# Rebalanced tail of a batched row-dot softmax: engine split of the seventh trip, load sizes and column split of the last trip, partial maxima, and placement of the constant column

A Trainium2 kernel in Tile, reviewed for correctness before it was run.

## The reference

~~~python
import numpy as np
def setup_inputs():
    B, N, D = 8, 4096, 512
    return {
        "x": np.random.randn(B, N, D).astype(np.float32),
        "y": np.random.randn(B, N, D).astype(np.float32),
    }
def reference(x, y):
    gram = np.matmul(x, y.transpose(0, 2, 1))
    diag = np.diagonal(gram, axis1=1, axis2=2)
    diag = diag - diag.max(axis=-1, keepdims=True)
    exp = np.exp(diag)
    return (exp / exp.sum(axis=-1, keepdims=True)).astype(np.float32)
import numpy as _np_drawn
_drawn = setup_inputs
def setup_inputs():
    _np_drawn.random.seed(257031952)
    return _drawn()
~~~

## The kernel before

This version passed the check below.

~~~python
from contextlib import ExitStack
import concourse.bass as bass
import concourse.tile as tile
from concourse import bass_utils, mybir
from concourse import bass_isa
from concourse._compat import with_exitstack
@with_exitstack
def kernel_body(
    ctx: ExitStack,
    tc: tile.TileContext,
    x: bass.AP,
    y: bass.AP,
    out: bass.AP,
):
    nc = tc.nc
    ctx.enter_context(tc.manual_schedule())
    f32 = mybir.dt.float32
    Alu = mybir.AluOpType
    Act = mybir.ActivationFunctionType
    X = mybir.AxisListType.X
    B, N, D = x.shape
    P = nc.NUM_PARTITIONS
    G = 32
    Q = P // G
    C = N // G
    R = 32
    H = R // 2
    K = 6
    W = 2
    F = H + 1
    L = 9
    E = 16
    V = D // 2
    S = B // Q * (C // R)
    xv = x.rearrange("(s b) (j c) d -> s (b j) c d", b=Q, j=G)
    yv = y.rearrange("(s b) (j c) d -> s (b j) c d", b=Q, j=G)
    ov = out.rearrange("(s b) (j c) -> s (b j) c", b=Q, j=G)
    big = ctx.enter_context(tc.tile_pool(name="big", bufs=1))
    small = ctx.enter_context(tc.tile_pool(name="small", bufs=1))
    xflat = [big.tile([P, R * D + E], f32, name=f"xs{i}") for i in range(2)]
    yflat = big.tile([P, R * D + E], f32, name="ys")
    xs = [t[:, : R * D].rearrange("p (r d) -> p r d", d=D) for t in xflat]
    ys = yflat[:, : R * D].rearrange("p (r d) -> p r d", d=D)
    side = big.tile([P, K, D], f32, name="side")
    diag = [small.tile([P, C + 2 * i], f32, name=f"diag{i}") for i in range(B // Q)]
    res = [small.tile([P, C], f32, name=f"res{i}") for i in range(B // Q)]
    def columns(t, r0, n):
        c0 = t % (C // R) * R + r0
        return slice(c0, c0 + n)
    def rows(t, r0, n):
        return xs[t % 2][:, r0 : r0 + n, :]
    def dots_of(t, r0, n):
        return diag[t * R // C][:, columns(t, r0, n)]
    def load_x(t, r0, n):
        nc.sync.dma_start(out=rows(t, r0, n), in_=xv[t * R // C, :, columns(t, r0, n), :])
    def load_y(t, r0, n):
        nc.sync.dma_start(out=ys[:, r0 : r0 + n, :], in_=yv[t * R // C, :, columns(t, r0, n), :])
    def products(t, r0, n, yt):
        xt = rows(t, r0, n)
        nc.vector.tensor_tensor(out=xt, in0=xt, in1=yt, op=Alu.mult)
    def sums(t, r0, n):
        nc.vector.tensor_reduce(out=dots_of(t, r0, n), in_=rows(t, r0, n), axis=X, op=Alu.add)
    def sums_act(t, r0, n):
        for r in range(r0, r0 + n):
            row = xs[t % 2][:, r, :]
            nc.scalar.activation(out=row, in_=row, func=Act.Copy, accum_out=dots_of(t, r, 1))
    def dot(xt, yt, out):
        nc.vector.scalar_tensor_tensor(
            out=xt, in0=xt, scalar=1.0, in1=yt, op0=Alu.mult, op1=Alu.mult, accum_out=out
        )
    def dots(t, r0, n):
        for r in range(r0, r0 + n):
            dot(xs[t % 2][:, r, :], ys[:, r, :], dots_of(t, r, 1))
    def over_quadrant(name, column, op, negate=False):
        got = small.tile([P, 1], f32, name=name)
        nc.vector.tensor_reduce(
            out=got, in_=column.to_broadcast([P, G]), axis=X, op=op, negate=negate, apply_transpose=True
        )
        return got
    def largest(out, d):
        nc.vector.tensor_reduce(out=out, in_=d, axis=X, op=Alu.max)
    def exps(i, d):
        mxp = small.tile([P, 1], f32, name=f"mxp{i}")
        largest(mxp, d)
        nmx = over_quadrant(f"nmx{i}", mxp, Alu.max, negate=True)
        sump = small.tile([P, 1], f32, name=f"sump{i}")
        nc.scalar.activation(out=res[i], in_=diag[i][:, :C], func=Act.Exp, bias=nmx, scale=1.0, accum_out=sump)
        return sump
    def normalize(i, sump):
        total = over_quadrant(f"sum{i}", sump, Alu.add)
        rc = small.tile([P, 1], f32, name=f"rc{i}")
        nc.vector.reciprocal(out=rc, in_=total)
        nc.vector.tensor_single_scalar(out=res[i], in_=res[i], scalar=rc, op=Alu.mult)
    nc.scalar.preload_act_table(Act.Exp)
    nc.vector.addr_align(128, offset=0, max_nops=0)
    nc.scalar.addr_align(128, offset=0, max_nops=0)
    nc.sync.drain()
    nc.sync.drain()
    for t in range(S - 2):
        load_x(t, 0, R)
        load_y(t, 0, R)
        nc.scalar.activation(out=side, in_=ys[:, R - K :, :], func=Act.Copy)
        if t == C // R:
            normalize(0, sump)
        products(t, 0, R - K, ys[:, : R - K, :])
        products(t, R - K, K, side)
        sums(t, 0, R - W)
        sums_act(t, R - W, W)
        if t == C // R - 1:
            sump = exps(0, diag[0])
    t = S - 2
    load_x(t, 0, R)
    load_y(t, 0, R)
    spare = rows(t + 1, R - L, L)
    nc.scalar.activation(out=spare, in_=ys[:, F - L : F, :], func=Act.Copy)
    products(t, 0, F - L, ys[:, : F - L, :])
    products(t, F - L, L, spare)
    products(t, F, R - F, ys[:, F:, :])
    sums(t, R - W, W)
    sums_act(t, 0, R - W)
    largest(diag[1][:, C + 1 :], diag[1][:, : C - 2 * R])
    t += 1
    nc.gpsimd.memset(yflat[:, R * D :], 1.0)
    chained = xflat[t % 2][:, R * D : R * D + 1]
    late = R * D - V
    upto = {load_x: 0, load_y: 0}
    done = 0
    for load, n in (
        (load_x, H - 1), (load_y, F), (load_x, 8), (load_y, 9), (load_x, 6), (load_y, 3), (load_y, 1)
    ):
        load(t, upto[load], n)
        upto[load] += n
        both = min(upto.values())
        dots(t, done, both - done)
        done = both
        if done == F:
            largest(diag[1][:, C : C + 1], diag[1][:, C - 2 * R : C - R + H])
    first = (R - 3) * D
    xt = xflat[t % 2]
    xrow = xv[t * R // C].rearrange("p c d -> p (c d)")
    end = ((t % (C // R)) + 1) * R * D
    nc.sync.dma_start(out=xt[:, first : late], in_=xrow[:, end - R * D + first : end - V])
    dots(t, done, 1)
    load_y(t, R - 2, 1)
    dots(t, R - 2, 1)
    load_y(t, R - 1, 1)
    dot(xt[:, late - V : late], yflat[:, late - V : late], chained)
    nc.sync.dma_start(out=xt[:, late : R * D], in_=xrow[:, end - V : end])
    dot(xt[:, late : R * D + 1], yflat[:, late : R * D + 1], dots_of(t, R - 1, 1))
    met = small.tile([P, C - R], f32, name="met")
    nc.scalar.activation(out=met, in_=diag[1][:, : C - R], func=Act.Copy)
    for p, n in ((0, H), (H, H), (2 * H, H), (3 * H, H), (4 * H, 2 * H), (6 * H, 2 * H)):
        nc.sync.dma_start(out=ov[0, p : p + n, :], in_=res[0][p : p + n, :])
    normalize(1, exps(1, diag[1][:, C - R + H :]))
    nc.scalar.dma_start(out=ov[1], in_=res[1])
_INS = ['x', 'y']
_OUTS = [((8, 4096), 'float32')]
def kernel(**inputs):
    import numpy as _np
    import concourse.bacc as _bacc
    import concourse.tile as _tile
    from concourse import mybir as _mybir
    from concourse.bass_utils import run_bass_kernel_spmd as _run
    nc = _bacc.Bacc("TRN2", target_bir_lowering=False, num_devices=1)
    arrays, args = {}, []
    for name in _INS:
        a = _np.ascontiguousarray(inputs[name])
        if a.dtype.kind in "iu":
            a = a.astype(_np.int64)
        arrays[f"in_{name}_dram"] = a
        args.append(nc.dram_tensor(f"in_{name}_dram", a.shape, _mybir.dt.from_np(a.dtype), kind="ExternalInput").ap())
    for i, (shape, dtype) in enumerate(_OUTS):
        dt = _mybir.dt.from_np(_np.dtype(dtype))
        args.append(nc.dram_tensor(f"out_{i}_dram", shape, dt, kind="ExternalOutput").ap())
    with _tile.TileContext(nc) as tc:
        kernel_body(tc, *args)
    r = _run(nc, [arrays], core_ids=[0])
    got = tuple(r.results[0][f"out_{i}_dram"] for i in range(len(_OUTS)))
    return got[0]
~~~

## The change

The kernel computes row dots of x and y and a softmax over 4096 of them per batch. This version shortens the tail. ScalarE takes all row sums of the seventh trip. The last row is split 192/320 instead of 256/256, and the last trip's first two x loads become 12 and 11 rows, so the second ends where the borrowed `spare` rows begin. One running maximum over columns 0 to 111 replaces two partial ones, and the constant 1.0 column is set once at the start by VectorE.

~~~diff
--- before.py
+++ after.py
@@ -29,9 +29,10 @@
     W = 2
     F = H + 1
     L = 9
     E = 16
-    V = D // 2
+    V = 5 * D // 8
+    U = D - V
     S = B // Q * (C // R)
     xv = x.rearrange("(s b) (j c) d -> s (b j) c d", b=Q, j=G)
     yv = y.rearrange("(s b) (j c) d -> s (b j) c d", b=Q, j=G)
     ov = out.rearrange("(s b) (j c) -> s (b j) c", b=Q, j=G)
@@ -93,8 +94,9 @@
         nc.vector.tensor_single_scalar(out=res[i], in_=res[i], scalar=rc, op=Alu.mult)
     nc.scalar.preload_act_table(Act.Exp)
     nc.vector.addr_align(128, offset=0, max_nops=0)
     nc.scalar.addr_align(128, offset=0, max_nops=0)
+    nc.vector.memset(yflat[:, R * D : R * D + 1], 1.0)
     nc.sync.drain()
     nc.sync.drain()
     for t in range(S - 2):
         load_x(t, 0, R)
@@ -115,27 +117,24 @@
     nc.scalar.activation(out=spare, in_=ys[:, F - L : F, :], func=Act.Copy)
     products(t, 0, F - L, ys[:, : F - L, :])
     products(t, F - L, L, spare)
     products(t, F, R - F, ys[:, F:, :])
-    sums(t, R - W, W)
-    sums_act(t, 0, R - W)
-    largest(diag[1][:, C + 1 :], diag[1][:, : C - 2 * R])
+    sums_act(t, 0, R)
     t += 1
-    nc.gpsimd.memset(yflat[:, R * D :], 1.0)
     chained = xflat[t % 2][:, R * D : R * D + 1]
     late = R * D - V
     upto = {load_x: 0, load_y: 0}
     done = 0
     for load, n in (
-        (load_x, H - 1), (load_y, F), (load_x, 8), (load_y, 9), (load_x, 6), (load_y, 3), (load_y, 1)
+        (load_x, R - L - 11), (load_y, F), (load_x, 11), (load_y, 9), (load_x, 6), (load_y, 3), (load_y, 1)
     ):
         load(t, upto[load], n)
         upto[load] += n
         both = min(upto.values())
         dots(t, done, both - done)
         done = both
         if done == F:
-            largest(diag[1][:, C : C + 1], diag[1][:, C - 2 * R : C - R + H])
+            largest(diag[1][:, C : C + 1], diag[1][:, : C - R + H])
     first = (R - 3) * D
     xt = xflat[t % 2]
     xrow = xv[t * R // C].rearrange("p c d -> p (c d)")
     end = ((t % (C // R)) + 1) * R * D
@@ -143,9 +142,9 @@
     dots(t, done, 1)
     load_y(t, R - 2, 1)
     dots(t, R - 2, 1)
     load_y(t, R - 1, 1)
-    dot(xt[:, late - V : late], yflat[:, late - V : late], chained)
+    dot(xt[:, late - U : late], yflat[:, late - U : late], chained)
     nc.sync.dma_start(out=xt[:, late : R * D], in_=xrow[:, end - V : end])
     dot(xt[:, late : R * D + 1], yflat[:, late : R * D + 1], dots_of(t, R - 1, 1))
     met = small.tile([P, C - R], f32, name="met")
     nc.scalar.activation(out=met, in_=diag[1][:, : C - R], func=Act.Copy)
~~~

## The check

The check is the build for the chip, then a run in the instruction-level simulator with its race detector on. The run must end, and the outputs must be finite and agree with the reference within bounds. The ways it can end:

A. it passes
B. a data race: two accesses to the same memory (SBUF, PSUM or DRAM) that nothing orders, a PSUM bank conflict among them
C. a semaphore race: a wait that different increments can meet, or an increment or clear that is not ordered with a wait and can change what the wait sees
D. deadlock or hang: instructions wait on each other for ever, whether the build finds the cycle, the simulator stops, or the run times out
E. NaN or inf turns up in an output or on the way
F. wrong values: finite, but they differ from the reference by more than the check allows
G. a read of memory that was never written or still holds another tile's data, or an access out of bounds
H. the build refuses the kernel: no space, an operand or instruction that the hardware rules do not allow, or a check of the builder such as low-precision accumulation
I. the chip stops the program with an error

## The review, before the run

Constants: C=128, R=32, H=16, F=17, L=9, V=320, U=192, S=8. `diag[1]` is allocated by `small.tile([P, C + 2 * i], f32, ...)` with i=1, so it has 130 columns, 0 to 129.

**Partial maxima in `diag[1]` (least trusted).** The old code used both extra columns. `largest(diag[1][:, C + 1 :], diag[1][:, : C - 2 * R])` wrote column 129, and `largest(diag[1][:, C : C + 1], ...)` wrote column 128.
- The change deletes the first call and widens the second to `diag[1][:, : C - R + H]`, columns 0 to 111. Mathematically that is enough.
- The allocation still has 130 columns, and the consumer is unchanged: `normalize(1, exps(1, diag[1][:, C - R + H :]))`. That open slice is columns 112 to 129, 18 of them.
- Remaining writers of `diag[1]` are `sums`, `sums_act`, `dots` and the final `dot` through `dots_of`, which reach columns 0 to 127, and the one `largest`, which writes 128. `met` and the Exp activation only read, and stop at 96 and 128. Nothing writes column 129.
- The pool has `bufs=1` and each tile its own name, so no earlier tile's data lies there. The bytes are simply never written, and the simulator holds NaN in them.
- `largest(mxp, d)` therefore reduces over 17 good values and one NaN on every partition. If the max propagates it, `mxp` and `nmx1` are NaN. `nmx1` is the bias of `Act.Exp`. The Trainium skill, "ScalarE: Activation LUTs", states that exp maps NaN to NaN. `res[1]`, `sump1`, `rc1` and `ov[1]`, batches 4 to 7, would all be NaN.
- Only a max that drops NaN would hide this.

**Last-trip load schedule.** x reaches 12, 23, 29; y reaches 17, 26, 29, 30. `done` goes 0, 12, 17, 17→23, 26, 29, 29. It equals F exactly once, so the new maximum is issued once, with columns 96 to 112 already written. Safe.

**Last-row split.** `late` = 16384−320 = 16064, and `late - U` = 15872 = 31·512, the start of row 31. The chained dot covers 192 columns and the final dot 320 plus the chained column. The first flat DMA moves 1216 columns on both sides and the second moves 320. Safe.

**Constant column.** `nc.vector.memset(yflat[:, R * D : R * D + 1], 1.0)` sets column 16384. Every y load writes only columns below 16384. The final dot reads up to `R * D + 1`, so only this one column of the pad is needed. Its reader is on the same engine and the dependency is tracked. Safe.

**Seventh trip.** `sums_act(t, 0, R)` writes columns 64 to 95 of `diag[1]`, each once, from rows the three `products` calls filled. The widened `largest` on VectorE reads them and waits on ScalarE; ScalarE waits only on work issued earlier, so there is no cycle. Safe.

**`spare` in the other x buffer.** It holds rows 23 to 31 of `xs[1]`. Loads of 12 and 11 rows end at 23, so only the third x load and the flat DMAs must wait for `products(t, F - L, L, spare)`, a tracked dependency. Safe.

**In-place final dot.** `chained` is an accumulator output at x column 16384, read by the next dot on the same engine with an overlapping operand that Tile tracks. The structure is as before. Safe.

**Space.** No tile shape changed; the big tiles take 209088 bytes per partition, as before. Safe.

**Semaphores.** None are hand-written, and no PSUM is used.

The doubt left is how the stop is named: as a non-finite value at the reduce or in the output, or as a read of unwritten memory. SBUF that was never written appears as NaN, which favours the former.

Chances: A 4, B 1, C 1, D 1, E 57, F 1, G 33, H 1, I 1.

Forecast: E.

## The result

The version read memory that it had not written, or went out of bounds.

~~~text
RuntimeError: Attempt to read data for sbuf tensor diag1_68 (id: 11) accessed memory that's partially uninitialized
~~~

## The repair

A later version passed the same check. Against the failing version:

~~~diff
--- before.py
+++ after.py
@@ -150,7 +150,7 @@
     nc.scalar.activation(out=met, in_=diag[1][:, : C - R], func=Act.Copy)
     for p, n in ((0, H), (H, H), (2 * H, H), (3 * H, H), (4 * H, 2 * H), (6 * H, 2 * H)):
         nc.sync.dma_start(out=ov[0, p : p + n, :], in_=res[0][p : p + n, :])
-    normalize(1, exps(1, diag[1][:, C - R + H :]))
+    normalize(1, exps(1, diag[1][:, C - R + H : C + 1]))
     nc.scalar.dma_start(out=ov[1], in_=res[1])
 _INS = ['x', 'y']
 _OUTS = [((8, 4096), 'float32')]
~~~

## Why

The fault lies between two places: a deletion near the end of the kernel, and a slice further down that was left as it was.

`diag[1]` is created by `small.tile([P, C + 2 * i], f32, name=f"diag{i}")` with i = 1 and C = 128, so it has columns 0 to 129. Columns 0 to 127 hold the dots. Columns 128 and 129 are extra places for partial maxima.

In the passing version both extra columns had a writer. `largest(diag[1][:, C + 1 :], diag[1][:, : C - 2 * R])` put the maximum of columns 0 to 63 into column 129. `largest(diag[1][:, C : C + 1], diag[1][:, C - 2 * R : C - R + H])` put the maximum of columns 64 to 111 into column 128.

The change deletes the first call and widens the second to read `diag[1][:, : C - R + H]`, columns 0 to 111. That single maximum covers what the two covered before. After it, column 129 has no writer. `dots_of` reaches columns 0 to 127 only, and the remaining `largest` call writes column 128.

The consumer still reads `diag[1][:, C - R + H :]`. With R = 32 and H = 16 the slice starts at 112, and its open end takes it to 129, which is 18 columns. Inside `exps`, `largest(mxp, d)` reads all of them. Seventeen were written and one was not.

That matches the message, which names sbuf tensor `diag1_68` and says the memory is "partially uninitialized". The message gives neither the column nor the instruction, but the code leaves one candidate. The other late readers of `diag[1]` stay inside written columns:
- The widened maximum reads columns 0 to 111. It is issued when `done == F`, after columns 96 to 112 have been filled.
- `met` reads columns 0 to 95.
- The Exp activation reads `diag[i][:, :C]`, columns 0 to 127.

The run stopped at the read. No NaN in an output was reported.

The repair changes one line, to `normalize(1, exps(1, diag[1][:, C - R + H : C + 1]))`. The slice is now columns 112 to 128: the last sixteen dots and the maximum of the first 112. Together they cover all 128 dots of the partition, so `mxp` is the true maximum. This is a cure and not a silencing, because the value left out carried no information and nothing needed it. Column 129 stays allocated and unused, which is harmless.

The rest of the change has nothing to do with the fault. The 192/320 split through `U` and `V`, the 12- and 11-row x loads, `sums_act(t, 0, R)` and the early `nc.vector.memset` all stand unaltered in the version that passed. Shrinking the allocation to `C + i` columns would also make the open slice end at 128; that form is not run.

The evidence does not settle what `largest` would have produced had the read been allowed, since nothing shown says how the max treats a NaN.

## On a chip

By the code it could do harm, depending on what bytes lie in column 129: a stale value no larger than the true maximum changes nothing, and a modestly larger one only lowers the exponents, which the division by the sum cancels apart from rounding and underflow. A very large one could drive the exponentials of a whole batch to zero, since `over_quadrant` spreads it over 32 partitions, and a NaN reaching the bias would give NaN by the Trainium skill, "ScalarE: Activation LUTs". This rests on the code and that page; nothing shown says what SBUF holds there, and no chip run is shown.

## The review in hindsight

The review named the cause exactly: 130 columns, an open slice reading 112 to 129, and no writer left for column 129. What decided it was listing every remaining writer of `diag[1]` after the deletion and comparing that list with the unchanged consumer.

It then chose letter E, with G second at 33. The step that went wrong is "SBUF that was never written appears as NaN, which favours the former." It assumed that the run would carry on until a non-finite value was noticed. The question was which failure comes first, and the read of column 129 in `largest(mxp, d)` precedes the exp and the output that depend on it. The tool refused that read itself.

For the same reason "Only a max that drops NaN would hide this" does not hold under this check: the refusal concerns the unwritten bytes and not the reduced value.

## What to carry to other kernels

When a change removes a writer of part of a buffer, list every reader of that buffer and compare the exact columns read with the columns still written. Open-ended slices deserve special care, because their end follows the allocation and not the data: here `C - R + H :` took in a scratch column that had lost its only writer. When forecasting how such a fault shows, place the read of unwritten bytes before any NaN it might cause, since the simulator can stop at the read.
